# A change to a kernel

A Trainium2 kernel in raw Bass. Each change is traced through the code before it is run; then its result is given, and at the end why.

## The inputs

From the reference program:

~~~python
D_MODEL = 1024
BATCH = 1
SEQ = 128
DEPTH = 2
DEC_BATCH = 1
DEC_SEQ = 256
PAST_LEN = 128
GRID_W = 64
ROPE_BASE = 10000.0
N_HEADS = 8
N_KV_HEADS = 2
GROUPS = N_HEADS // N_KV_HEADS
HEAD_DIM = 64
WINDOW = 128
BLOCK = 128
Q_DIM = N_HEADS * HEAD_DIM
KV_DIM = N_KV_HEADS * HEAD_DIM
POOL_SIZES = (2, 4, 8, 16)
N_POOL_GROUPS = len(POOL_SIZES)
POOL_DIM = D_MODEL // 2
POOL_GROUP_DIM = POOL_DIM // N_POOL_GROUPS
IN_DIM = Q_DIM + 2 * KV_DIM + POOL_DIM
MIX_OUT = Q_DIM + POOL_DIM
CONV_DIM = D_MODEL
CONV_WIDTH = 31
N_KEYS = 128
N_EXPERTS = N_KEYS * N_KEYS
PEER_HEADS = 8
PEER_QDIM = 256
PEER_HALF = PEER_QDIM // 2
PEER_TOPK = 16
PEER_CHUNK = 128
N_ATTN_LAYERS = (DEPTH + 1) // 2
N_CONV_LAYERS = DEPTH // 2
EPS = 1e-6
NEG = -1e30
kernel_name = "hybrid_prefix_diffusion_step"
_drawn_inputs = setup_inputs
def setup_inputs(seed: int = 0) -> dict:
    key = jax.random.key(seed)
    ks = iter(jax.random.split(key, 40))
    nrm = lambda shape, s=1.0: jax.random.normal(next(ks), shape, jnp.float32) * s
    D = D_MODEL
    L, LA, LC = DEPTH, N_ATTN_LAYERS, N_CONV_LAYERS
    return {
        'x_prompt': nrm((BATCH, SEQ, D)),
        'x_sample': nrm((DEC_BATCH, DEC_SEQ, D)),
        'c': nrm((DEC_BATCH, D)),
        'cache_k': nrm((DEC_BATCH, LA, PAST_LEN, N_KV_HEADS, HEAD_DIM)),
        'cache_v': nrm((DEC_BATCH, LA, PAST_LEN, N_KV_HEADS, HEAD_DIM)),
        'c_ctx': nrm((D,)),
        'mod_w': nrm((L, D, 6 * D), 0.5 * D ** -0.5),
        'mod_b': nrm((L, 6 * D), 0.02),
        'norm_mix_g': 1.0 + nrm((L, D), 0.1),
        'norm_ffn_g': 1.0 + nrm((L, D), 0.1),
        'w_in': nrm((LA, D, IN_DIM), D ** -0.5),
        'attn_sink': nrm((LA, N_HEADS)),
        'w_pool': nrm((LA, N_POOL_GROUPS, POOL_GROUP_DIM, POOL_GROUP_DIM), POOL_GROUP_DIM ** -0.5),
        'pool_scale': 1.0 + nrm((LA, POOL_DIM), 0.1),
        'w_out': nrm((LA, MIX_OUT, D), MIX_OUT ** -0.5),
        'conv_w1': nrm((LC, D, 2 * CONV_DIM), D ** -0.5),
        'conv_b1': nrm((LC, 2 * CONV_DIM), 0.02),
        'conv_dw': nrm((LC, CONV_WIDTH, CONV_DIM), CONV_WIDTH ** -0.5),
        'conv_dw_b': nrm((LC, CONV_DIM), 0.02),
        'conv_ln_g': 1.0 + nrm((LC, CONV_DIM), 0.1),
        'conv_ln_b': nrm((LC, CONV_DIM), 0.02),
        'conv_w2': nrm((LC, CONV_DIM, D), CONV_DIM ** -0.5),
        'conv_b2': nrm((LC, D), 0.02),
        'peer_wq': nrm((L, D, PEER_HEADS * PEER_QDIM), D ** -0.5),
        'peer_keys': nrm((L, PEER_HEADS, 2, N_KEYS, PEER_HALF), PEER_HALF ** -0.5),
        'peer_u': nrm((L, N_EXPERTS, D), D ** -0.5),
        'peer_v': nrm((L, N_EXPERTS, D), 1.0),
        'final_norm_g': 1.0 + nrm((D,), 0.1),
    }
def setup_inputs(seed=0):
    import zlib
    import numpy as np
    out = dict(_drawn_inputs(seed))
    spreads = {}
    factors = {'attn_sink': 6.1,
     'conv_b1': 4.651,
     'conv_dw_b': 3.775,
     'conv_ln_b': 4.989,
     'conv_b2': 3.75}
    for name, (base, spread) in spreads.items():
        noise = np.random.default_rng([zlib.crc32(name.encode()), seed]).standard_normal(out[name].shape)
        drawn = base * np.exp(spread * noise) if base else spread * noise
        out[name] = __import__('jax').numpy.asarray(drawn.astype(out[name].dtype))
    for name, factor in factors.items():
        out[name] = (out[name] * factor).astype(out[name].dtype)
    return out
~~~

## The kernel

This version passes the check below. Parts that the changes do not touch are left out, as marked.

~~~python
from contextlib import ExitStack
import concourse.bass as bass
from concourse import mybir
import numpy as np
ALU = mybir.AluOpType
ACT = mybir.ActivationFunctionType
AX = mybir.AxisListType
F32 = mybir.dt.float32
F32R = mybir.dt.float32r
BF16 = mybir.dt.bfloat16
U32 = mybir.dt.uint32
P = 128
D = 1024
KC = D // P
# ... lines 15 to 21 left out
GRID_W = 64
HEAD_DIM = 64
# ... lines 24 to 39 left out
N_KEYS = 128
# ... lines 41 to 49 left out
NCHUNK = ND // CHUNK
# ... lines 51 to 55 left out
PIECES = len(PIECE_AT)
A_PAIRS = 4
TURN = 2 * SPAN
TURNS = N_KEYS // TURN
HOTS = 2
SETS = CHUNK // TOK
SLOTS = PEER_HEADS * TOPK
UVBUFS = 4
TABLE_STEPS = GBLOCKS // 2
SLOT_AT = ((0, 2, 4, 6), (0, 2, 4, 5, 7))
PER_EIGHT = tuple(len(a) for a in SLOT_AT)
TAIL_STEPS = tuple(SLOTS - TABLE_STEPS - N_KEYS // 8 * per for per in PER_EIGHT)
TAIL_EVERY = tuple(TAIL // steps for steps in TAIL_STEPS)
STAIR = (4, 16)
STAIRS = STAIR[0] * TOPK + (TOPK - STAIR[0]) * STAIR[0]
assert all(steps * every == TAIL for steps, every in zip(TAIL_STEPS, TAIL_EVERY))
assert all(per * (TURN // 8) % UVBUFS == 0 for per in PER_EIGHT)
WBUFS = 4
WORK = 16600
RING = 4
LEAD = 2
MOD_BLOCKS = DEPTH * 6 * KC
SUM_BLOCKS = MOD_BLOCKS - KC
MSLOTS = 4
# ... lines 80 to 91 stand in the diff
_m = _r = 0
for _name, _count in SEGMENTS:
    M0[_name], R0[_name] = _m, _r
    _m += _count
    _r += 0 if _name[0] == "v" else _count
BLOCKS = _m
AHEAD = 10 + LEAD
SEGS = ((0, 0, CTX), (1, CTX, LAT))
def since(engine, semaphore, count):
    if isinstance(count, int) and count <= 0:
        return
    engine.wait_ge(semaphore, count)
def rounds(engine, count, body, peel=False):
    if peel:
        body(0)
    with engine.Fori(int(peel), count) as i:
        body(i)
def constants():
    quarter = HEAD_DIM // 4
    freqs = (np.float32(10000.0) ** (-np.arange(quarter, dtype=np.float32) / np.float32(quarter))).astype(np.float32)
    t = np.arange(LAT)
    rows = (t // GRID_W).astype(np.float32)[None, :] * freqs[:, None]
    cols = (t % GRID_W).astype(np.float32)[None, :] * freqs[:, None]
    ang = np.concatenate([rows, rows, cols, cols, rows, rows, cols, cols], 0).astype(np.float32)
    turn = np.zeros((P, P), np.float32)
    for base in range(0, P, 2 * quarter):
        for j in range(quarter):
            turn[base + quarter + j, base + j] = -1.0
            turn[base + j, base + quarter + j] = 1.0
# ... lines 121 to 131 left out
    return {
        "c_cos": np.cos(ang).astype(np.float32), "c_sin": np.sin(ang).astype(np.float32), "c_turn": turn,
        "c_ident": np.eye(P, dtype=np.float32), "c_mask": mask, "c_inv": inv,
    }
def build(nc, io):
    ctx = ExitStack()
    with ctx:
        def sb(name, shape, dt=F32):
            return ctx.enter_context(nc.sbuf_tensor(name, shape, dt))
        def sem(name):
            return ctx.enter_context(nc.semaphore(name))
# ... lines 143 to 151 left out
        sums = sb("sums", [P, MSLOTS, 2])
# ... lines 153 to 164 left out
        turn = sb("turn", [P, P])
# ... lines 166 to 178 left out
        ps = ctx.enter_context(nc.psum_tensor("ps", [P, 8, 512], F32))
# ... lines 180 to 197 left out
        mod_w = hots[:, :].rearrange("p (s d) -> p s d", s=MSLOTS)
        c_all = keys[:, :, :].rearrange("p a k -> p (a k)").rearrange("p (g d) -> p g d", g=2)
        a_out = ga[:, :, :].rearrange("p a t -> p (a t)")[:, 0:4 * ND].rearrange("p (a t) -> p a t", a=4)
        c_ps = ps[:, 6:8, :].rearrange("p a b -> p (a b)")
# ... lines 202 to 263 left out
        hf_flat = hf[:, :, :].rearrange("p k t -> p (k t)")
        uv_rows = (hf_flat[:, 0:2 * D], uv_work, uv_stat[:, :], hots[:, 0:2 * D])
        y_rows = region(NT, D, at=4096)
        mod_late = region(MSLOTS, D, at=4096)
        c_rows = uv_work.rearrange("p (g d) -> p g d", g=2)
        unread_q = wf[:, :, :].rearrange("p a t -> p (a t)").bitcast(BF16).rearrange("p (g d) -> p g d", g=2)
        small_loaded = sem("small_loaded")
        keys_loaded = sem("keys_loaded")
        first_loaded = sem("first_loaded")
        c_loaded = sem("c_loaded")
        mod_raw = [sem(f"mod_raw{j}") for j in range(MSLOTS)]
        raw_ready = [sem(f"raw_ready{j}") for j in range(RING)]
        consts_ready = sem("consts_ready")
        pads_ready = sem("pads_ready")
        iota_ready = sem("iota_ready")
        c_ready = sem("c_ready")
        shift_loaded = [sem(f"shift_loaded{k}") for k in range(KC)]
        shift_summed = sem("shift_summed")
        shift_copied = sem("shift_copied")
# ... lines 283 to 288 stand in the diff
        hi_ready = sem("hi_ready")
        lo_ready = sem("lo_ready")
        block_done = sem("block_done")
        proj_taken = sem("proj_taken")
        sq_ready = sem("sq_ready")
        stat_ready = sem("stat_ready")
        var_ready = sem("var_ready")
        std_ready = sem("std_ready")
        z_ready = sem("z_ready")
        hi_part = sem("hi_part")
        operand_ready = sem("operand_ready")
        dve_order = sem("dve_order")
        act_order = sem("act_order")
        turn_done = sem("turn_done")
        v_done = sem("v_done")
        v_taken = sem("v_taken")
        roped = sem("roped")
        logits_done = sem("logits_done")
        max_ready = sem("max_ready")
# ... lines 308 to 340 left out
        identr_ready = sem("identr_ready")
# ... lines 342 to 361 left out
        def one(ap, n):
            return ap[bass.ds(n, 1)].rearrange("a p n -> (a p) n")
# ... lines 364 to 366 left out
        small = [
            (sink[:, :], io["sink"]), (pool_scale[:, :], io["pool_scale"]),
            (b1[:, :], io["b1"]), (dw[:, :, :], io["dw"]), (cvecs[:, :, :], io["cvecs"]),
            (turn[:, :], io["c_turn"]), (cos, io["c_cos"]), (sin, io["c_sin"]),
            (mask, io["c_mask"]), (inv, io["c_inv"]), (w_pool, io["w_pool"]), (cache_k, io["cache_k"]),
            (cache_v, io["cache_v"]),
        ]
        block = ctx.enter_context(nc.Block())
        @block.sync
        def _(sp):
            def conditioning():
                sp.dma_start(c_all, io["c"]).then_inc(c_loaded, 16)
            def mod_load(n):
                if n >= MSLOTS:
                    sp.wait_ge(mod_summed, 2 * (n - MSLOTS + 1))
                sp.dma_start(mod_w[:, n % MSLOTS, :], one(io["mod_w"], n)).then_inc(mod_raw[n % MSLOTS], 16)
            def load(name, n, m_mod):
                sp.dma_start(raw[:, m_mod % RING, :], one(io[name], n)).then_inc(raw_ready[m_mod % RING], 16)
            def stream(name, first, count, body):
                m0, r0 = M0[name] + first, R0[name] + first
                if count == body:
                    for j in range(body):
                        sp.wait_ge(lo_ready, r0 + j - RING + 1)
                        load(name, first + j, m0 + j)
                    return
                with sp.Fori(0, count // body) as i:
                    for j in range(body):
                        sp.wait_ge(lo_ready, i * body + (r0 + j - RING + 1))
                        load(name, i * body + (first + j), m0 + j)
            def gates(i, span, n):
                rows = slice(n * NCHUNK // PIECES, (n + 1) * NCHUNK // PIECES)
                sp.dma_start(g_in[span % 2][:, rows].unsqueeze(1),
                             g_spans[:, bass.ds(i * 2 + span, 1), rows]).then_inc(g_loaded[span % 2], 16)
            def mod_load_late(k):
                sp.dma_start(mod_late[:, k, :], one(io["mod_w"], SWEEP_MODS[k])).then_inc(mod_raw[k], 16)
            for dst, src in ((x[:, :, :], io["x"]), (mod_b[:, :], io["mod_b"]), (gains[:, :, :], io["gains"]),
                             (ident[:, :], io["c_ident"]), (cvec[:, :, :], io["c_cols"])):
                sp.dma_start(dst, src).then_inc(first_loaded, 16)
            conditioning()
            for k in range(KC):
                if k % 4 == 3:
                    load("in", k // 4, k // 4)
                sp.dma_start(shift_w[k], one(io["shift_w"], k)).then_inc(shift_loaded[k], 16)
# ... lines 410 to 412 left out
            for dst, src in small:
                sp.dma_start(dst, src).then_inc(small_loaded, 16)
# ... lines 415 to 420 left out
            for m in range(RING):
                if n < MOD_EARLY - 8:
# ... lines 423 to 425 left out
            while n < MOD_EARLY - 4:
# ... lines 427 to 431 left out
            sp.wait_ge(c_ready, 3)
            sp.dma_start(c_dram[:, :], c_all.rearrange("p g d -> p (g d)")).then_inc(c_stored, 16)
            sp.wait_ge(proj_taken, R0["out"] + 1)
            sp.wait_ge(c_stored, 16)
            sp.dma_start(uv_work, c_dram[:, :]).then_inc(c_rows_loaded, 16)
            for layer in range(DEPTH):
                blocks = QUERY_MODS[layer]
                if layer:
                    sp.wait_ge(rows_used, SLOTS)
                    sp.dma_start(uv_work, c_dram[:, :]).then_inc(c_rows_loaded, 16)
                stream(f"wq{layer}", 0, RING, RING)
                if layer == 0:
                    sp.wait_ge(mod_summed, 2 * MOD_EARLY)
                    sp.dma_start(keys[:, :, :], io["keys"][0]).then_inc(keys_loaded, 16)
                else:
                    sp.wait_ge(conv_done, KC - CONV_DVE)
                for n in blocks[:MSLOTS]:
                    mod_load(n)
                for m in range(RING, HS):
                    stream(f"wq{layer}", m, 1, 1)
                    if m in QUERY_AT[:len(blocks) - MSLOTS]:
                        mod_load(blocks[MSLOTS + QUERY_AT.index(m)])
                stream(f"u{layer}", 0, N_KEYS - SPAN, 4)
                for s in range(2):
                    sp.wait_ge(g_stored[s], 16 * (layer + 1) * (NCHUNK // 2))
                    sp.wait_ge(a_stored[s], 16 * (layer * (N_KEYS // 4) + A_PAIRS // 2))
                for n in range(PIECES):
                    stream(f"u{layer}", N_KEYS - SPAN + n * (SPAN // PIECES), SPAN // PIECES, SPAN // PIECES)
                    gates(0, 0, n)
                    sp.dma_start(a_in[:, 2 * n:2 * n + 2, :].rearrange("p a t -> p (a t)"),
                                 one(a_dram, n)).then_inc(a_loaded[n], 16)
# ... lines 463 to 465 left out
                for s in range(2):
                    sp.wait_ge(a_stored[s], 16 * (layer + 1) * (N_KEYS // 4))
                if layer == 0:
                    sp.wait_ge(s_done, HS)
                    sp.wait_ge(mod_summed, 2 * SWEEP_MODS.start)
                    conditioning()
                    for k in range(MSLOTS):
                        mod_load_late(k)
                def turn(i, final, mods):
                    for j in range(TURN):
                        if final and j >= TURN - RING and not after:
                            return
                        sp.wait_ge(block_done, i * TURN + (v0 + j + 1))
                        if not final or j < TURN - RING:
                            load(name, i * TURN + (j + RING), v0 + j)
                        else:
                            load(after, j - (TURN - RING), v0 + j)
                        span, at = j // SPAN, j % SPAN
                        if at in PIECE_AT and not (final and span):
# ... lines 485 to 498 stand in the diff
                    turn(TURNS - 1, True, ())
                if layer == 0:
                    sp.wait_ge(mod_summed, 2 * SWEEP_MODS.stop)
                    sp.dma_start(keys[:, :, :], io["keys"][1]).then_inc(keys_loaded, 16)
                    stream("w1", RING, 16 - RING, 4)
                    stream("w2", 0, 8, 4)
            for k in range(0, KC, 2):
                sp.wait_ge(out_ready, k + 2)
                sp.dma_start(io["y"][:, k:k + 2], hf[:, k:k + 2, :]).then_inc(out_stored, 16)
            sp.wait_ge(out_stored, 16 * KC // 2)
            sp.wait_ge(state_out, 32)
        @block.gpsimd
        def _(pool):
            nc.gpsimd.iota(iota_b[:, :], pattern=[[1, P]], base=0, channel_multiplier=0,
                           allow_small_or_imprecise_dtypes=True).then_inc(iota_ready, 1)
            nc.gpsimd.iota(iota16[:, :], pattern=[[2 * N_KEYS, TOPK]], base=0,
                           channel_multiplier=0).then_inc(iota_ready, 1)
            def low(r, m):
# ... lines 517 to 519 left out
            def lows(name, first, count):
                m0, r0 = M0[name] + first, R0[name] + first
# ... lines 522 to 528 left out
            def gather(layer, q):
                if q >= UVBUFS:
                    pool.wait_ge(rows_used, layer * SLOTS + q - UVBUFS + 1)
                nc.gpsimd.indirect_dma_start(
                    out=uv_rows[q % UVBUFS], out_offset=None, in_=io[f"uv{layer}"],
# ... lines 534 to 607 left out
        @block.scalar
        def _(act):
# ... lines 610 to 614 left out
            def high(i, step, m, wait_free=True):
# ... lines 616 to 619 left out
                nc.scalar.activation(w_hi[:, m % RING, :], raw[:, m % RING, :], ACT.Copy).then_inc(hi_ready, 1)
# ... lines 621 to 630 left out
            nc.scalar.activation(ident_r[:, :], ident[:, :], ACT.Copy).then_inc(identr_ready, 1)
            nc.scalar.activation(cvec[:, :, :], cvec[:, :, :], ACT.Silu).then_inc(c_ready, 1)
            act.wait_ge(c_loaded, 16)
            nc.scalar.activation(c_ps, c_all[:, 0, :], ACT.Silu).then_inc(c_ready, 1)
# ... lines 635 to 640 left out
                roots[0] += 1
                preload(ACT.Ln)
                act.wait_ge(var_ready, roots[0])
                settle(nc.scalar.activation(stat[:, 1, 0:width], stat[:, 0, 0:width], ACT.Ln))
                nc.scalar.activation(stat[:, 2, 0:width], stat[:, 1, 0:width], ACT.Exp, scale=-0.5).then_inc(std_ready, 1)
            def normalise(n):
                root(T)
                if n == 0:
                    for m in range(LEAD):
                        high(0, 0, m, wait_free=False)
                    act.wait_ge(shift_summed, 1)
                    nc.scalar.activation(shift_rows, ps[0:2, ACC + 2:ACC + 4, :].rearrange("p a b -> p (a b)"),
                                         ACT.Copy).then_inc(shift_copied, 1)
                if n == 2 * DEPTH:
                    return
                layer, which = NORMS[n]
                for k in range(KC):
                    act.wait_ge(z_ready, (n + n // 3) * KC + k + 1)
                    for g, start, count in SEGS:
# ... lines 660 to 665 stand in the diff
                m0 = M0[name]
                act.wait_ge(mod_ready, [MOD_EARLY - 2 * KC, SWEEP_MODS.stop][layer] // MSLOTS)
                with act.Fori(0, 2) as i:
                    for j in range(4):
                        ahead(i, 4, m0 + j)
                        projected(i, 4, m0 + j)
                        for g, start, n in SEGS:
                            k = i * 4 + j
                            col = bass.ds(i * 4 + ((layer * 6 + part) * KC + j), 1)
                            bias = gb2[:, bass.ds(k, 1), g:g + 1].rearrange("p a b -> p (a b)") if name == "w2" else 0.0
                            last = nc.scalar.activation(
                                hf[:, bass.ds(k, 1), start:start + n],
                                ps[:, PROJ + (R0[name] + j) % 2, start:start + n].unsqueeze(1), ACT.Identity,
                                scale=mod[:, col, g:g + 1].rearrange("p a b -> p (a b)"), bias=bias)
                        last.then_inc(proj_taken, 1)
            def attention():
                act.wait_ge(small_loaded, 16 * len(small))
                def exponentials(n):
                    b = n % 3
# ... lines 685 to 694 left out
                for c in range(10):
# ... lines 696 to 704 left out
                    if c < 5:
                        last = nc.scalar.activation(qk[:, c, :], src[:, 0:T], ACT.Copy)
                    elif c < 9:
                        for g, start, n in SEGS:
                            at = PAD * (g + 1) + start
                            last = nc.scalar.activation(u_pad[:, c - 5, at:at + n], src[:, start:start + n], ACT.Copy)
                    else:
                        last = nc.scalar.activation(hf[:, 0, :], src[:, 0:T], ACT.Copy)
                    last.then_inc(proj_taken, 1)
                act.wait_ge(v_done, 1)
                nc.scalar.activation(v_nat.rearrange("p n d -> p (n d)"), ps[:, PROJ, 0:T], ACT.Copy).then_inc(v_taken, 1)
                act.wait_ge(v_taken, 1)
                act.dma_start(io["state_k"], qk[:, 4, 0:CTX]).then_inc(state_out, 16)
                act.dma_start(io["state_v"], v_nat[:, 0, :]).then_inc(state_out, 16)
                def transposed(n):
# ... lines 720 to 722 left out
                    first, rest = p_t[n % 2]
                    nc.scalar.activation(first, ps[:, 6, :], ACT.Copy)
                    nc.scalar.activation(rest, ps[:, 7, 0:ROW - 512], ACT.Copy).then_inc(pt_copied, 1)
                def pair(c):
                    act.wait_ge(att_done, 2 * c + 2)
                    nc.scalar.activation(hf[:, c, :], ps[:, PROJ + c % 2, 0:T], ACT.Copy).then_inc(att_taken, 1)
# ... lines 729 to 747 left out
            def convolution():
# ... lines 749 to 758 left out
                for c in range(KC - CONV_DVE):
                    for j in range(CONV_WIDTH):
# ... lines 761 to 764 left out
                        nc.scalar.activation(diag[:, j, :], ident[:, :], ACT.Copy,
# ... lines 766 to 784 left out
            def scores(layer):
# ... lines 786 to 790 left out
                def queries(i):
                    def query(j):
# ... lines 793 to 796 left out
                        nc.scalar.activation(ga[:, j, :], ps[:, PROJ + (r0 + j) % 2, 0:T],
                                             ACT.Copy).then_inc(proj_taken, 1)
                    def take(j):
                        act.wait_ge(s_done, i * 4 + (layer * HS + j + 1))
                        nc.scalar.activation(
                            s_all[:, :, bass.ds(i * 4 + j, 1), :].rearrange("p n a k -> p n (a k)"),
                            ps[:, ACC + j, 0:T].rearrange("p (n k) -> p n k", n=NT), ACT.Copy).then_inc(s_taken, 1)
# ... lines 804 to 812 left out
            def gelu(layer, i, step, m, r, count):
# ... lines 814 to 818 left out
                if count % 2:
                    act.wait_ge(proj_taken, i * step + (r + 1))
                    act.dma_start(one(a_dram, i * (step // 2) + count // 2),
                                  a_out[:, j - 1:j + 1, :].rearrange("p a t -> p (a t)")).then_inc(a_stored[pair], 16)
            def experts(layer):
                m0, r0 = M0[f"u{layer}"], R0[f"u{layer}"]
                def plain(i, first=0, count=4):
                    for j in range(first, first + count):
                        ahead(i, 4, m0 + j)
                        gelu(layer, i, 4, m0 + j, r0 + j, j)
                def weight(i, per, q):
# ... lines 830 to 833 left out
                    nc.scalar.activation(wgt[:, at], wgt[:, at], ACT.Copy, scale=gate_s[:, at]).then_inc(wgt_ready, 1)
# ... lines 835 to 839 left out
                def with_table(i):
                    for j in range(2 * SETS):
# ... lines 842 to 849 left out
                        nc.scalar.activation(
                            stage[:, s, :, tok:tok + TOK].rearrange("p k t -> p t k"),
                            ps[:, ACC, :].rearrange("p (t k) -> p t k", k=N_KEYS), ACT.Copy).then_inc(g_taken, 1)
                        if j % 2 == 0:
                            weight(i, SETS, j // 2)
                        if j % SETS == SETS - 1:
                            act.wait_ge(g_taken, i * (2 * SETS) + (layer * GBLOCKS + j + 1))
                            act.dma_start(one(g_dram, i * 2 + s),
# ... lines 858 to 866 left out
                def beside(i, last):
                    for j in range(8):
                        if j % 2 and not last:
                            act.wait_ge(w_ready, i * 8 + (layer * N_KEYS + j + 1))
                            n = j // 2
                            act.dma_start(a_in[:, 2 * n:2 * n + 2, :].rearrange("p a t -> p (a t)"),
                                          one(a_dram, i * A_PAIRS + (n + A_PAIRS))).then_inc(a_loaded[n], 16)
# ... lines 874 to 878 left out
                for half in range(2):
# ... lines 880 to 883 left out
                    for t in range(1, NT):
                        nc.scalar.activation(y_rows[:, t, half * 512:(half + 1) * 512], ps[:, Y_DENSE[t] + half, :],
                                             ACT.Copy).then_inc(y_taken[half], 1)
# ... lines 887 to 899 left out
        @block.vector
        def _(dve):
# ... lines 902 to 916 left out
            def mod_group(i, step, block, k, g, ring=mod_w, first=None, rows=c_all, out=unread):
                if k == 0 and g == 0:
                    since(dve, mod_ready, i * (step // MSLOTS) + block // MSLOTS)
                if g == 0:
                    dve.wait_ge(mod_raw[k], i * (16 * step // MSLOTS) + 16 * (block // MSLOTS + 1))
                since(dve, mod_summed, i * (2 * step) + (2 * (block + k) + g - 1))
                nc.vector.tensor_tensor_reduce(out[:, g, :], ring[:, k, :],
                                               rows[:, g, :] if g or first is None else first, 1.0, 0.0,
                                               ALU.mult, ALU.add, accum_out=sums[:, k, g:g + 1]).then_inc(mod_summed, 1)
            def mod_bias(i, step, block):
                dve.wait_ge(mod_summed, i * (2 * step) + (2 * (block + MSLOTS)))
                at = bass.ds(i * step + (block + KC), MSLOTS)
                tt(mod[:, at, :], sums[:, :, :], broad(mod_b[:, at], [P, MSLOTS, 2], 2), ALU.add).then_inc(mod_ready, 1)
            def mod_four(i):
                for k in range(MSLOTS):
                    for g in range(2):
                        mod_group(i, MSLOTS, 0, k, g, first=c_ps)
                mod_bias(i, MSLOTS, 0)
# ... lines 935 to 942 left out
            def pipelined(first, second):
                for k in range(KC + 1):
                    if k < KC:
                        first(k)
# ... lines 947 to 959 left out
            def normalise(n):
# ... lines 961 to 967 left out
                if n == 0:
                    dve.wait_ge(c_ready, 3)
                    rounds(dve, MOD_FIRST // MSLOTS, mod_four, peel=True)
                    dve.wait_ge(mod_ready, MOD_FIRST // MSLOTS)
# ... lines 972 to 1001 left out
            def attention():
                with dve.Fori(MOD_FIRST // MSLOTS, LATE_MODS // MSLOTS) as i:
# ... lines 1004 to 1011 left out
                def late_mod(n):
                    block, k = LATE_MODS + n // MSLOTS * MSLOTS, n % MSLOTS
                    for g in range(2):
                        mod_group(0, 0, block, k, g)
                    if k == MSLOTS - 1:
                        mod_bias(0, 0, block)
# ... lines 1018 to 1059 left out
                for k in range(KC):
                    late_mod(MSLOTS + k)
                    if k == KC - 1:
                        dve.wait_ge(mod_ready, MOD_EARLY // MSLOTS)
# ... lines 1064 to 1113 left out
            def top_keys(layer):
# ... lines 1115 to 1148 left out
                    for h in range(half):
                        last = nc.vector.max_index(pos[:, at_high[h]], top[:, high[h]], cand[:, h, :])
                    settle(last)
                    fours, offset = quarters.bitcast(U32), ranks
                    settle(ts(fours, pos, wide - 1, None, ALU.bitwise_and))
                    settle(stt(offset, fours, 1.0 / wide - 1.0, pos, ALU.mult, ALU.add))
                    settle(ts(offset, offset, float(wide), -float(TOPK * (TOPK - wide)), ALU.mult, ALU.add))
                    settle(tt(fours, offset, pos, ALU.max))
                    rank = sides.bitcast(U32).rearrange("p (s k) -> p s k", s=2)
                    ts(rank[:, 0, :], fours, TOPK * (TOPK - 1), 4, ALU.bitwise_and, ALU.logical_shift_left)
                    settle(ts(rank[:, 1, :], fours, TOPK - 1, 8, ALU.bitwise_and, ALU.logical_shift_left))
                    shape = [P, half, TOPK, TOPK]
                    for side in range(2):
                        settle(tt(marks, broad(rank[:, side, :].rearrange("p (h k) -> p h k", h=half), shape, 3),
                                  broad(keys_of[:, :, side, :], shape, 2), ALU.bitwise_xor))
                        last = settle(nc.vector.tensor_reduce(
                            sel[:, 1 + side, t, slots[0].start:slots[-1].stop].rearrange("p (h k) -> p h k", h=half),
                            marks, AX.X, ALU.min))
                blocks = QUERY_MODS[layer]
# ... lines 1168 to 1178 stand in the diff
                    for t, c in each:
                        last = nc.vector.max(vals[:, t, c, 0:8], s_all[:, t, c, :])
                    settle(last)
                    for t, c in each:
                        last = nc.vector.max_index(key_u[:, t, c, 0:8], vals[:, t, c, 0:8], s_all[:, t, c, :])
                    settle(last)
                    for t, c in each:
                        last = nc.vector.match_replace(s_all[:, t, c, :], vals[:, t, c, 0:8], s_all[:, t, c, :], LOWEST)
                    settle(last)
                    for t, c in each:
                        last = nc.vector.max(vals[:, t, c, 8:16], s_all[:, t, c, :])
                    settle(last)
# ... lines 1191 to 1197 stand in the diff
                for t in range(NT):
                    for part in range(2):
                        candidates(t, part)
                    if t == 0:
                        settle(stt(gate_s[:, :], sel[:, 1, 0, :], float(N_KEYS), sel[:, 2, 0, :], ALU.mult, ALU.add))
                        nc.vector.tensor_copy(picked[:, :], gate_s[:, :]).then_inc(chosen_ready, 1)
                best = sel[:, 0].rearrange("p n (h k) -> p (n h) k", k=TOPK)
                tt(sel[:, 3].rearrange("p n (h k) -> p (n h) k", k=TOPK), best,
                   best[:, :, 0:1].broadcast_to([P, NT * PEER_HEADS, TOPK]), ALU.subtract).then_inc(top_ready, 1)
                nc.vector.memset(y_sparse, 0.0)
                dve.wait_ge(exp_done, layer + 1)
                e = sel[:, 3].rearrange("p n (h k) -> p (n h) k", k=TOPK)
                settle(nc.vector.tensor_reduce(gsum[:, 0, :], e, AX.X, ALU.add))
                settle(nc.vector.reciprocal(gsum[:, 1, :], gsum[:, 0, :]))
                settle(tt(e, e, broad(gsum[:, 1, :], [P, NT * PEER_HEADS, TOPK], 2), ALU.mult))
                nc.vector.tensor_copy(gate_s[:, :], sel[:, 3, 0, :]).then_inc(sel_ready, 1)
                dve.wait_ge(cols_done, layer + 1)
                settle(nc.vector.tensor_copy(col_key, ps[:, ACC, :].rearrange("p (s t) -> p s t", s=2)))
                settle(nc.vector.tensor_copy(col_g, ps[:, ACC + 1, 0:ND]))
# ... lines 1217 to 1251 left out
            def sweep(layer):
                base = layer * N_KEYS
                v0 = M0[f"v{layer}"]
                def turn(i, final, mods):
                    for j in range(TURN):
                        span, pair = j // SPAN, j // 2 % A_PAIRS
                        if j % 2 == 0:
                            dve.wait_ge(a_loaded[pair],
                                        i * (16 * TURN // (2 * A_PAIRS)) + 16 * (base // (2 * A_PAIRS) + j // (2 * A_PAIRS) + 1))
                        if j % SPAN == 0:
                            dve.wait_ge(g_loaded[span], i * (16 * PIECES) + 16 * PIECES * (layer * TURNS + 1))
                        dve.wait_ge(block_done, i * TURN + (v0 + j - WBUFS + 1))
                        tt(wf[:, j % WBUFS, :].rearrange("p (c t) -> p c t", t=CHUNK),
                           a_in[:, j % (2 * A_PAIRS), :].rearrange("p (c t) -> p c t", t=CHUNK),
                           g_in[span][:, :, (j % SPAN) * CHUNK:(j % SPAN + 1) * CHUNK], ALU.mult).then_inc(w_ready, 1)
                        if j % 8 in SLOT_AT[layer]:
                            step(layer, i, PER_EIGHT[layer] * (TURN // 8),
                                 TABLE_STEPS + TAIL_STEPS[layer] + j // 8 * PER_EIGHT[layer] + SLOT_AT[layer].index(j % 8))
                        if j // 8 in mods:
                            if layer == 0 and isinstance(i, int) and i == 0 and j == 8:
                                dve.wait_ge(c_ready, 4)
# ... lines 1273 to 1281 stand in the diff
                if layer == 0:
# ... lines 1283 to 1289 stand in the diff
                add_row(layer, 0, 0, SLOTS - 1)
                if layer == 0:
                    dve.wait_ge(mod_ready, SWEEP_MODS.stop // MSLOTS)
                    at = (6 + 2) * KC
                    settle(tt(gb2[:, :, :], mod[:, at:at + KC, :], broad(cvecs[:, 3, :], [P, KC, 2], 2), ALU.mult))
                    mod_scales([2, 3])
                dve.wait_ge(rows_used, (layer + 1) * SLOTS)
                for half in range(2):
                    nc.vector.tensor_copy(y_rows[:, 0, half * 512:(half + 1) * 512],
                                          ps[:, Y_SPARSE + half, :]).then_inc(y_taken[half], 1)
                for k in range(KC):
                    dve.wait_ge(y_turned, layer * KC + k + 1)
                    for g, start, n in SEGS:
                        cols = slice(start, start + n)
                        last = stt(x[:, k, cols], ps[:, Y_BANK[k], cols], mod_col(layer, 5, k, g), x[:, k, cols],
                                   ALU.mult, ALU.add)
                    last.then_inc(x_ready, 1)
                dve.wait_ge(x_ready, (layer + 1) * KC)
            for k in range(KC):
# ... lines 1309 to 1317 left out
        @block.tensor
        def _(pe):
# ... lines 1320 to 1322 left out
            def project(i, step, m, r, chunks=(), first=0):
# ... lines 1324 to 1326 left out
                out, s = ps[:, PROJ + r % 2, 0:T - first], m % RING
                for n, k in enumerate(chunks or range(KC)):
# ... lines 1329 to 1332 left out
                    mm(out, w_hi[:, s, cols], h_hi[:, k, first:], start=n == 0, stop=False)
                    mm(out, w_hi[:, s, cols], h_lo[:, k, first:], start=False, stop=False)
                    last = mm(out, w_lo[:, s, cols], h_hi[:, k, first:], start=False, stop=n == KC - 1)
# ... lines 1336 to 1368 left out
            def attention():
                def scores_of(n):
                    c, kv = n // 2, n % 2
                    rows = slice(HEAD_DIM * kv, HEAD_DIM * (kv + 1))
# ... lines 1373 to 1375 left out
                    mm(ps[:, bank, 0:CTX], qk[rows, c, 0:CTX], qk[rows, 4, 0:CTX], start=True, stop=True)
                    for b in range(2):
                        out = ps[:, bank, CTX:CTX + T] if b == 0 else ps[:, bank + 1, 0:T]
                        q = qk[rows, c, CTX + b * P:CTX + (b + 1) * P]
                        mm(out[:, 0:PAST], q, cache_k[rows, :], start=True, stop=True)
                        last = mm(out[:, PAST:], q, qk[rows, 4, CTX:T], start=True, stop=True)
                    last.then_inc(logits_done, 1)
                project_pair(M0["in"], R0["in"])
                for c in range(2, 9):
                    project(0, 0, M0["in"] + c, R0["in"] + c)
                    if c == 5:
                        pe.wait_ge(small_loaded, 16 * len(small))
                        pe.wait_ge(proj_taken, R0["in"] + 5)
                        for q in range(5):
                            last = mm(ps[:, ACC + q // 2, (q % 2) * LAT:(q % 2 + 1) * LAT], turn[:, :],
# ... lines 1391 to 1410 left out
                def values_of(n):
                    c, kv = n // 2, n % 2
                    rows = slice(HEAD_DIM * kv, HEAD_DIM * (kv + 1))
# ... lines 1414 to 1418 left out
                    lat = (cache_v[:, rows], v_nat[:, 1, rows], v_nat[:, 2, rows])
                    s = 0
                    for piece, vs in enumerate(((v_nat[:, 0, rows],), lat, lat)):
                        for a, v in enumerate(vs):
                            last = mm(ps[rows, PROJ + c % 2, piece * P:(piece + 1) * P], v,
# ... lines 1424 to 1483 left out
                        for t in range(NT):
                            last = mm(ps[:, ACC + j, t * P:(t + 1) * P], ga[:, j, t * P:(t + 1) * P],
                                      keys[:, bass.ds(i * 4 + j, 1), :].rearrange("p a k -> p (a k)"),
                                      start=True, stop=True)
                        last.then_inc(s_done, 1)
                    if isinstance(i, int) and i == 0:
                        project_pair(m0, r0)
                    else:
                        project(i, 4, m0, r0)
                        project(i, 4, m0 + 1, r0 + 1)
                        score(0)
                    for j in range(2, 4):
                        project(i, 4, m0 + j, r0 + j)
                        if isinstance(i, int) and i == 0 and j == 2:
                            score(0)
                        score(j - 1)
                    score(3)
                rounds(pe, HS // 4, queries, peel=True)
            def experts(layer):
                m0, r0 = M0[f"u{layer}"], R0[f"u{layer}"]
                pe.wait_ge(identr_ready, 1)
                for k in range(KC):
                    out = h_rows[:, k * P:(k + 1) * P]
                    mm(out, h_hi[:, k, 0:NS], ident_r[:, :], start=True, stop=False)
                    last = mm(out, h_lo[:, k, 0:NS], ident_r[:, :], start=False, stop=True)
                last.then_inc(h_rows_ready, 1)
                with pe.Fori(0, UBLOCKS // 4) as i:
                    for j in range(4):
                        project(i, 4, m0 + j, r0 + j, first=NS)
                pe.wait_ge(sel_ready, layer + 1)
                for a, s in enumerate((1, 2, 3)):
                    for t in range(ND_TILES):
                        at = a % 2 * ND + t * P
                        last = nc.tensor.transpose(ps[:, ACC + a // 2, at:at + P], sel[:, s, NT - ND_TILES + t, :],
                                                   ident[:, :])
                last.then_inc(cols_done, 1)
                def with_table(i):
                    for j in range(2 * SETS):
                        project(i, 2 * SETS, m0 + UBLOCKS + j, r0 + UBLOCKS + j, first=NS)
                        b = j % HOTS
                        base = layer * GBLOCKS + j
                        pe.wait_ge(hot_ready, i * (2 * SETS) + (base + 1))
# ... lines 1526 to 1531 left out
                for j in range(UBLOCKS + GBLOCKS, N_KEYS):
                    project(0, 0, m0 + j, r0 + j, first=NS)
# ... lines 1534 to 1536 left out
                def block_of(i, j, first=False, final=False):
# ... lines 1538 to 1540 left out
                    for half in range(2):
                        for t in range(ND_TILES):
                            last = mm(ps[:, Y_DENSE[NT - ND_TILES + t] + half, :], wf[:, b, t * P:(t + 1) * P],
                                      raw[:, s, half * 512:(half + 1) * 512], start=first, stop=final)
# ... lines 1545 to 1547 left out
                for j in range(8):
                    block_of(0, j, first=j == 0)
# ... lines 1550 to 1582 left out
def laid_out(i):
    def chunks(w):
        rows, cols = w.shape
        return w.reshape(KC, P, cols // P, P).transpose(2, 1, 0, 3).reshape(cols // P, P, rows)
# ... lines 1587 to 1597 left out
    a = {
# ... lines 1599 to 1611 left out
        "mod_w": i["mod_w"].transpose(0, 2, 1).reshape(MOD_BLOCKS, P, D)[KC:],
        "shift_w": i["mod_w"][0, :, :D].reshape(KC, P, D),
# ... lines 1614 to 1616 left out
    for layer in range(DEPTH):
# ... lines 1618 to 1624 left out
def kernel(**inputs):
# ... lines 1626 to 1629 left out
    io = {n: nc.dram_tensor(f"in_{n}", a.shape, mybir.dt.from_np(a.dtype), kind="ExternalInput").ap()
          for n, a in arrays.items()}
    for n, shape in OUTS.items():
        io[n] = nc.dram_tensor(f"out_{n}", shape, F32, kind="ExternalOutput").ap()
    build(nc, io)
# ... lines 1635 to 1640 left out
~~~

## The check

Each version is built for the chip and then run in the instruction-level simulator with its race detector on. The run must end, and the outputs must be finite and agree with the reference within bounds. A version can fail by a data race, a semaphore race, a deadlock, NaN or inf, wrong values, a read of memory that it has not written, or a refusal by the build. The simulator fills memory that was never written with NaN and refuses most reads of bytes that still belong to an earlier tile.

## Change 1, to the kernel above

~~~diff
--- before.py
+++ after.py
@@ -80,12 +80,13 @@
 MOD_EARLY = 4 * KC
 MOD_FIRST = KC
 LATE_MODS = MOD_EARLY - 12
-QUERY_MODS = (range(MOD_EARLY, MOD_EARLY + 12), range(SUM_BLOCKS - KC, SUM_BLOCKS))
-QUERY_FIRST, QUERY_EACH = 6, 2
+QUERY_MODS = (range(MOD_EARLY, MOD_EARLY + 8), range(SUM_BLOCKS - KC, SUM_BLOCKS))
+QUERY_FIRST, QUERY_EACH = (4, 6), (1, 2)
 QUERY_AT = (4, 5, 6, 7, 8, 9, 12, 13)
 SWEEP_MODS = range(QUERY_MODS[0].stop, QUERY_MODS[1].start)
 MOD_ROUNDS = len(SWEEP_MODS) // MSLOTS
-OTHER_TURN = {0: 1, 2: 2}
+OTHER_TURN = {0: 0, 1: 1, 2: 2}
+LAST_TURN = {0: 0}
 SEGMENTS = [("in", 10), ("out", 8), ("wq0", HS), ("u0", N_KEYS), ("v0", N_KEYS),
             ("w1", 16), ("w2", 8), ("wq1", HS), ("u1", N_KEYS), ("v1", N_KEYS)]
 M0, R0 = {}, {}
@@ -283,6 +284,7 @@
         shift_done = sem("shift_done")
         mod_summed = sem("mod_summed")
         c_stored = sem("c_stored")
+        c_copied = sem("c_copied")
         c_rows_loaded = sem("c_rows_loaded")
         mod_ready = sem("mod_ready")
         scales_ready = sem("scales_ready")
@@ -485,14 +487,14 @@
                             gates(i, span + 1, PIECE_AT.index(at))
                         if j // 8 in mods and j % 2:
                             block, k = SWEEP_MODS.start + mods[j // 8] * MSLOTS, j % 8 // 2
-                            sp.wait_ge(mod_summed, i * (4 * MSLOTS) + 2 * (block + k + 1))
-                            sp.dma_start(mod_late[:, k, :], one(io["mod_w"], i * (2 * MSLOTS) + (block + MSLOTS + k))
+                            sp.wait_ge(mod_summed, i * (6 * MSLOTS) + 2 * (block + k + 1))
+                            sp.dma_start(mod_late[:, k, :], one(io["mod_w"], i * (3 * MSLOTS) + (block + MSLOTS + k))
                                          ).then_inc(mod_raw[k], 16)
                 if layer == 0:
                     turn(0, False, {1: 0, 2: 1, 3: 2})
                     with sp.Fori(1, TURNS - 1) as i:
                         turn(i, False, OTHER_TURN)
-                    turn(TURNS - 1, True, {0: OTHER_TURN[0]})
+                    turn(TURNS - 1, True, {})
                 else:
                     with sp.Fori(0, TURNS - 1) as i:
                         turn(i, False, ())
@@ -660,6 +662,9 @@
                         last = nc.scalar.activation(h_hi[:, k, start:start + count], hf[:, k, start:start + count],
                                                     ACT.Identity, bias=mod_col(layer, 3 * which, k, g))
                     last.then_inc(hi_part, 1)
+                if n == 1:
+                    act.wait_ge(c_rows_loaded, 16)
+                    nc.scalar.activation(c_ps, c_rows[:, 0, :], ACT.Copy).then_inc(c_copied, 1)
             def high_operand(k):
                 nc.scalar.activation(h_hi[:, k, :], hf[:, k, :], ACT.Copy).then_inc(hi_part, 1)
             def gated(name, layer, part):
@@ -1168,11 +1173,13 @@
                 def query_sums(first, count):
                     for n in blocks[first:first + count]:
                         for g in range(2):
-                            mod_group(0, 0, n // MSLOTS * MSLOTS, n % MSLOTS, g, rows=c_rows, out=unread_q)
+                            mod_group(0, 0, n // MSLOTS * MSLOTS, n % MSLOTS, g, first=None if layer else c_ps, rows=c_rows, out=unread_q)
                         if n % MSLOTS == MSLOTS - 1:
                             mod_bias(0, 0, n // MSLOTS * MSLOTS)
                 dve.wait_ge(c_rows_loaded, 16 * (layer + 1))
-                query_sums(0, QUERY_FIRST)
+                if layer == 0:
+                    dve.wait_ge(c_copied, 1)
+                query_sums(0, QUERY_FIRST[layer])
                 for q in range(HS // 4):
                     dve.wait_ge(s_taken, layer * HS + 4 * (q + 1))
                     each = [(t, c) for t in range(NT) for c in range(4 * q, 4 * q + 4)]
@@ -1191,7 +1198,7 @@
                     for t, c in each:
                         last = nc.vector.max_index(key_u[:, t, c, 8:16], vals[:, t, c, 8:16], s_all[:, t, c, :])
                     settle(last)
-                    query_sums(QUERY_FIRST + q * QUERY_EACH, QUERY_EACH)
+                    query_sums(QUERY_FIRST[layer] + q * QUERY_EACH[layer], QUERY_EACH[layer])
                 dve.wait_ge(mod_ready, blocks.stop // MSLOTS)
                 nc.vector.tensor_copy(vals_ps, vals)
                 settle(tt(key_m, key_u, broad(iota16[:, :], [P, NT, HS, TOPK], 1, 1), ALU.bitwise_or))
@@ -1273,9 +1280,9 @@
                                 for s in range(2):
                                     dve.wait_ge(a_stored[s], 16 * (N_KEYS // 4))
                             block = SWEEP_MODS.start + mods[j // 8] * MSLOTS
-                            mod_group(i, 2 * MSLOTS, block, j % 8 // 2, j % 2, mod_late)
+                            mod_group(i, 3 * MSLOTS, block, j % 8 // 2, j % 2, mod_late)
                             if j % 8 == 7:
-                                mod_bias(i, 2 * MSLOTS, block)
+                                mod_bias(i, 3 * MSLOTS, block)
                         if final and layer == 0 and j == SPAN + 8:
                             dve.wait_ge(w_ready, N_KEYS - SPAN)
                             settle(nc.vector.memset(a_pad, 0.0))
@@ -1283,7 +1290,7 @@
                     turn(0, False, {1: 0, 2: 1, 3: 2})
                     with dve.Fori(1, TURNS - 1) as i:
                         turn(i, False, OTHER_TURN)
-                    turn(TURNS - 1, True, OTHER_TURN)
+                    turn(TURNS - 1, True, LAST_TURN)
                 else:
                     with dve.Fori(0, TURNS) as i:
                         turn(i, False, ())
~~~

### Trace

1. The diff, in order.
- Constants: `QUERY_MODS[0]` becomes blocks 32..39 (was 32..43); `SWEEP_MODS` becomes 40..79 (was 44..79). `QUERY_FIRST`, `QUERY_EACH` become per layer, (4, 6) and (1, 2). `OTHER_TURN` has three rounds; `LAST_TURN = {0: 0}` is new.
- New semaphore `c_copied`.
- Sync `turn`: strides 6*MSLOTS and 3*MSLOTS; the last turn gets `{}`.
- Scalar `normalise`, n == 1: waits for `c_rows_loaded`, copies `c_rows[:, 0, :]` into `c_ps` (PSUM banks 6 and 7), increments `c_copied`.
- Vector `query_sums`: in layer 0, group g == 0 reads `c_ps` instead of `c_rows`; one wait on `c_copied`; per-layer counts.
- Vector `turn`: step 3*MSLOTS, and the last turn uses `LAST_TURN`.

2. Sweep rounds. KC = 8 and MSLOTS = 4. The old plan had 36 blocks, 9 rounds: 3 in turn 0, 2 per middle turn, 2 in the last, so TURNS = 4 and TURN = 32, which gives `j // 8` the range 0..3. The new plan has 40 blocks, 10 rounds: turn 0 does rounds 0, 1, 2; turn 1 adds 12 blocks and does 3, 4, 5; turn 2 does 6, 7, 8; turn 3 does round 9. Round 9 is block 40 + 36 = 76, and its `mod_ready` wait is 3*3 + 10 = 19 = 76/4. All ten rounds are covered once.

3. Are the late loads matched? Sync loads `block + MSLOTS + k` after `mod_summed >= i*24 + 2*(block + k + 1)`, that is, after the slot's old block is summed in both groups. Round 0 is loaded before the turns; rounds 0..8 then load rounds 1..9. The last turn with `{}` loads nothing, since round 9 is in place. For i = 2, mods value 2, k = 3: block 48, wait 48 + 2*52 = 152 = 2*(75 + 1), and the load is block 24 + 55 = 79. The `mod_raw[k]` wait grows by 48 per turn, three loads of 16 per slot. These counts agree.

4. Does the query phase stall? Sync loads 32..35, then at m = 4, 5, 6, 7 loads 36..39, waiting for `mod_summed` 66, 68, 70, 72. Vector sums 32..35 in `query_sums(0, 4)` before any `s_taken` wait, so those waits are met early. Then q = 0..3 sum 36, 37, 38, 39, and block 39 triggers the bias. `dve.wait_ge(mod_ready, 10)` is met by ten biases. In layer 1, six blocks then two at q = 0, and empty slices afterwards. No cycle appears. Sync's later wait of 2*40 = 80 before `conditioning()` still covers every query sum that reads a slot.

5. The new operand. `c_ps` is float32 [P, 1024] in PSUM and `mod_w` is in SBUF; the Trainium skill allows a Vector instruction one PSUM tensor input, and `mod_four` already uses that pair. The Scalar copy writes float32 to PSUM, also legal. Its source is `uv_work`, filled by `sp.dma_start(uv_work, c_dram[:, :])` and awaited through `c_rows_loaded` 16. `c_copied` has one increment, and Vector waits for 1 in layer 0. The read has a proper producer.

6. Who else owns banks 6 and 7 while Vector reads them? In `scores`, projections use `PROJ + r % 2`, and scores use `ps[:, ACC + j, ...]` for j = 0..3: six banks. The values of PROJ and ACC are in unseen lines, but two facts bound them. `transposed` reads banks 6 and 7 while `values_of` results stand in `PROJ + c % 2`, which puts PROJ elsewhere. At the start `c_ps` holds the conditioning row that `mod_four` reads, while `shift_rows` is read from `ACC + 2:ACC + 4`; both are live around normalise 0, so that range is not 6:8. So PROJ and ACC..ACC+3 leave 6 and 7 as the free pair in `scores`, presumably the reason for the change.

7. When does that pair stop being free? PE's `scores` ends with `rounds(pe, HS // 4, queries, peel=True)`, and `experts` follows at once, printed whole at its head: `pe.wait_ge(identr_ready, 1)`, then for each k two matmuls into `out = h_rows[:, k * P:(k + 1) * P]`, 1024 float32 columns, two banks of the only PSUM tensor. Which banks? The definition of `h_rows` is left out, so the neighbours must tell.

8. At that point the last `score(3)` has just written ACC + 3, and Scalar's `take(3)` still has to read it, on `s_done`. The `h_rows` matmuls wait for no `s_taken`. Had `h_rows` covered ACC + 2 or ACC + 3, PE would have overwritten unread scores in the passing version. It cannot be the PROJ pair either, because `project(i, 4, m0 + j, ...)` of the u blocks writes PROJ immediately afterwards and `h_rows_ready` announces rows to be read later. ACC and ACC + 1 are rewritten by `cols_done` transposes. What is left is the pair 6 and 7, the banks of `c_ps`.

9. Is PE held until Vector has finished with `c_ps`? Vector reads it in `query_sums(4 + q, 1)`. For q = 3 the block 39 sum comes after `dve.wait_ge(s_taken, 16)` and after max, max_index, match_replace, max and max_index over twelve columns. `s_taken` 16 itself needs PE's last `score(3)`. After that `score(3)`, PE needs only `identr_ready`, raised once near the kernel's start, before the `h_rows` matmuls.

10. Could an indirect wait close it? Sync's stream waits on `lo_ready` and on `mod_summed` up to 72, which is block 35, all summed before q = 0. Nothing there covers 36..39, and the `h_rows` matmuls use `h_hi`, `h_lo` and `ident_r`, already present, with no new stream block. `sel_ready`, a Vector semaphore that PE waits on, comes only after the first u projections. So no increment made after block 39's sum precedes the `h_rows` write.

11. Concretely: PE finishes score 15, Scalar copies it, Vector spends some sixty instructions on q = 3 before reading 1024 columns of banks 6 and 7; PE meanwhile issues its 16 small matmuls into them. The engines run their own instruction streams, and the Trainium skill orders them only through semaphores. Vector would then multiply by rows of h instead of the conditioning vector, giving wrong modulation for block 39, possibly 38. It is also a TensorE write against a VectorE read of one bank and quadrant, which the skill names a collision.

12. The remaining place: Scalar's write of `c_ps` at normalise 1 comes after its own copies out of banks 6 and 7 in `transposed`. Whether PE uses those banks for statistics there stands in unseen lines; that is not needed for the finding.

13. Weighing. Round counts, strides, raw loads and legality hold. The unordered pair is Vector's `c_ps` read in the later `query_sums` of layer 0 against PE's `h_rows` write. The bank placement is derived, not printed, which leaves some doubt. The race detector should report this before any output is compared, so the forecast is a data race, with wrong values behind it.

Verdict before the run: it fails with a data race (chance of passing: 8 in 100).

### Result

The version failed with a data race.

~~~text
PsumBankConflict: PSUM bank conflict (core 0): PE WRITE(ps) and the earlier DVE READ(ps) both use PSUM bank 6, partitions 0-31, and nothing orders them: the earlier instruction is DVE instruction #550 and engine PE is only synchronized with DVE instructions through #360.
Prior Instruction I-7610 : DVE TENSOR_TENSOR_REDUCE wait:S[mod_summed]>=75 out=[dt.bfloat16@work_set+25824:[[33200, 128], [1, 1024]], dt.float32@sums_set+4:[[8, 128], [1, 1]]] in=[dt.float32@hots_set+2048:[[4096, 128], [1, 1024]], dt.float32@ps_set+3072:[[4096, 128], [1, 1024]], 0, 1] isa_opcode=174 verify=True op_name=TENSOR_TENSOR_REDUCE rd1_en=True subdim=0 shape=CustomDveShape.TTSS imm2=0.0 row=1 perf_max=0 stateful=False 
Current Instruction I-14432 :  PE Matmult wait:S[identr_ready]>=1 out=[dt.float32@ps_set+3072:[[4096, 128], [1, 128]]] in=[dt.float32r@ident_r_set:[[128, 128], [1, 128]], dt.float32r@h_hi_set:[[3072, 128], [1, 128]]] start_tensor_calc=True stop_tensor_calc=False tile_size=(128, 128) tile_position=(0, 0) 
~~~

## Trying a fix

Steps 7 to 11 found this fault. The DVE read waiting on `mod_summed` 75 is block 38, group 0, reading `c_ps` in bank 6; the PE write is the first `h_rows` matmul, behind `identr_ready` alone. PE needs a wait covering blocks 38 and 39.

~~~diff
--- before.py
+++ after.py
@@ -1510,4 +1510,6 @@
                 m0, r0 = M0[f"u{layer}"], R0[f"u{layer}"]
                 pe.wait_ge(identr_ready, 1)
+                if layer == 0:
+                    pe.wait_ge(mod_summed, 2 * SWEEP_MODS.start)
                 for k in range(KC):
                     out = h_rows[:, k * P:(k + 1) * P]
~~~

The wait for 80 counts both groups of block 39, the last `c_ps` read of layer 0. Vector waits for 80 in `mod_bias` before any later increment, so the count is safe. Those sums need only scores already issued and loads gated by at most 72, so no cycle is visible. The remaining risk is another use of banks 6 and 7 in left-out lines, or a fault the first one hid. Chance of passing: 84 in 100.

The patched version passed the check.

The run confirms, in the simulator only since the patched version was not run on a chip, that the wait for 80 orders the `h_rows` writes after the `c_ps` reads and that no further fault shows. The patch cures the fault and keeps the whole change. It gives up an overlap: in layer 0 the `h_rows` matmuls, and the u projections queued behind them, start only after block 39 is summed.

## Why change 1 failed

The deciding rule comes from the Trainium skill's PSUM page: two engines that use one bank and quadrant must be ordered. Before the change these lines were safe because `query_sums` read `rows=c_rows`, in SBUF, so PE's early write to the bank met no Vector read there. The page records error status and wrong data for overlapping accesses, so the result on a chip can be wrong too (not run).

The trace in hindsight. The forecast of a data race was right. Steps 9 and 10 decided it, and they hold. Steps 6 to 8 placed `h_rows` by elimination, its definition being left out; `ps_set+3072` confirms bank 6, since 3072 is 6 * 512 floats. Excluding ACC and ACC + 1 was the weakest link there.

The message names block 38, which step 11 offered only as "possibly 38"; block 39, summed later by the same engine, is unordered too, and step 10 already says that nothing PE waits for covers any of blocks 36 to 39. The message names only one pair; the wait for 80 covers all four blocks (none was run alone). Step 12's doubt about Scalar's write of `c_ps` is settled in the simulator by the patched version, which leaves that copy in place and passes.

To carry over. When an operand moves from SBUF into a PSUM bank reused by phase, find the next use of that bank by another engine, a read included, and check that its waits cover the last new read, not only the data it consumes.
